# Attention phase on the tensor engine: interleaving of score products, value product and transpose

A Trainium2 kernel in raw Bass, reviewed for correctness before it was run.

## The reference

~~~python
import math
import jax, jax.numpy as jnp
from jax import lax
import numpy as np
D_MODEL = 1024
BATCH = 1
SEQ = 1024
DEPTH = 2
N_MIXERS = 2
N_ATTN_LAYERS = (DEPTH + 1) // 2
N_POOL_LAYERS = DEPTH // 2
EPS = 1e-6
HEAD_DIM = 64
N_HEADS = D_MODEL // (2 * HEAD_DIM)
ATTN_WIDTH = N_HEADS * 2 * HEAD_DIM
Q_BLOCK = 128
NUM_BUCKETS = 32
MAX_EXACT = NUM_BUCKETS // 2
MAX_DISTANCE = 128
POOL_WINDOWS = (2, 4, 8, 16)
N_POOL_GROUPS = len(POOL_WINDOWS)
GROUP_WIDTH = D_MODEL // N_POOL_GROUPS
N_EXPERT_GROUPS = 4
EXPERTS_PER_GROUP = 8
N_EXPERTS = N_EXPERT_GROUPS * EXPERTS_PER_GROUP
TOP_K = 2
EXPERT_FF = D_MODEL // 2
EXPERT_BLOCK = 128
kernel_name = "hybrid_diffattn_pool_hmoe"
def rms_norm(x, gain):
    xf = x.astype(jnp.float32)
    y = xf * lax.rsqrt(jnp.mean(xf * xf, axis=-1, keepdims=True) + EPS)
    return (y * gain.astype(jnp.float32)).astype(x.dtype)
def rel_bucket(dist):
    n = jnp.maximum(dist, 0)
    nf = jnp.maximum(n, 1).astype(jnp.float32)
    large = MAX_EXACT + (jnp.log(nf / MAX_EXACT) / math.log(MAX_DISTANCE / MAX_EXACT)
                         * (NUM_BUCKETS - MAX_EXACT)).astype(jnp.int32)
    large = jnp.minimum(large, NUM_BUCKETS - 1)
    return jnp.where(n < MAX_EXACT, n, large)
def diff_attention(h, w_qkv, q_gain, k_gain, lq1, lk1, lq2, lk2, subln_gain, w_o, rel_bias, lambda_init):
    B, S, _ = h.shape
    qkv = h @ w_qkv
    q, k, v = jnp.split(qkv, 3, axis=-1)
    q = rms_norm(q.reshape(B, S, N_HEADS, 2, HEAD_DIM), q_gain) * (HEAD_DIM ** -0.5)
    k = rms_norm(k.reshape(B, S, N_HEADS, 2, HEAD_DIM), k_gain)
    v = v.reshape(B, S, N_HEADS, 2 * HEAD_DIM)
    lam = (jnp.exp(jnp.sum(lq1.astype(jnp.float32) * lk1.astype(jnp.float32)))
           - jnp.exp(jnp.sum(lq2.astype(jnp.float32) * lk2.astype(jnp.float32))) + lambda_init)
    n_blk = S // Q_BLOCK
    qb = q.reshape(B, n_blk, Q_BLOCK, N_HEADS, 2, HEAD_DIM).transpose(1, 0, 2, 3, 4, 5)
    k_pos = jnp.arange(S)
    def one_block(args):
        qi, bi = args
        q_pos = bi * Q_BLOCK + jnp.arange(Q_BLOCK)
        dist = q_pos[:, None] - k_pos[None, :]
        bias = rel_bias.astype(jnp.float32)[rel_bucket(dist)].transpose(2, 0, 1)
        logits = jnp.einsum('bqhcd,bkhcd->bhcqk', qi, k).astype(jnp.float32) + bias[None, :, None]
        logits = jnp.where((dist >= 0)[None, None, None], logits, -jnp.inf)
        p = jax.nn.softmax(logits, axis=-1)
        a = p[:, :, 0] - lam * p[:, :, 1]
        return jnp.einsum('bhqk,bkhe->bqhe', a.astype(v.dtype), v)
    o = lax.map(one_block, (qb, jnp.arange(n_blk)))
    o = o.transpose(1, 0, 2, 3, 4).reshape(B, S, N_HEADS, 2 * HEAD_DIM)
    o = rms_norm(o, subln_gain) * (1.0 - lambda_init)
    return o.reshape(B, S, ATTN_WIDTH) @ w_o
def multiscale_pool(h, w_in, w_group, w_out, scale):
    B, S, _ = h.shape
    u = (h @ w_in).reshape(B, S, N_POOL_GROUPS, GROUP_WIDTH)
    uf = u.astype(jnp.float32)
    csum = jnp.cumsum(uf, axis=1)
    pos1 = jnp.arange(1, S + 1)
    outs = []
    for g, w in enumerate(POOL_WINDOWS):
        c = csum[:, :, g]
        shifted = jnp.pad(c, ((0, 0), (w, 0), (0, 0)))[:, :S]
        cnt = jnp.minimum(pos1, w).astype(jnp.float32)[None, :, None]
        outs.append((c - shifted) / cnt - uf[:, :, g])
    pooled = jnp.stack(outs, axis=2).astype(h.dtype)
    mixed = jnp.einsum('bsgc,gce->bsge', pooled, w_group).reshape(B, S, D_MODEL)
    return (mixed @ w_out) * scale
def routed_experts(xf, expert, weight, w_gate, w_up, w_down):
    T, D = xf.shape
    A = T * TOP_K
    e_flat = expert.reshape(A)
    tok = jnp.arange(A, dtype=jnp.int32) // TOP_K
    wt = weight.reshape(A)
    order = jnp.argsort(e_flat)
    e_sorted = e_flat[order]
    counts = jnp.bincount(e_flat, length=N_EXPERTS)
    padded = (counts + EXPERT_BLOCK - 1) // EXPERT_BLOCK * EXPERT_BLOCK
    pad_end = jnp.cumsum(padded)
    pad_start = pad_end - padded
    start = jnp.cumsum(counts) - counts
    dest = pad_start[e_sorted] + jnp.arange(A) - start[e_sorted]
    n_blocks = -(-A // EXPERT_BLOCK) + N_EXPERTS
    P = n_blocks * EXPERT_BLOCK
    slot_tok = jnp.full((P,), T, jnp.int32).at[dest].set(tok[order])
    slot_w = jnp.zeros((P,), jnp.float32).at[dest].set(wt[order])
    block_expert = jnp.minimum(
        jnp.searchsorted(pad_end, jnp.arange(n_blocks) * EXPERT_BLOCK, side='right'), N_EXPERTS - 1)
    x_pad = jnp.concatenate([xf, jnp.zeros((1, D), xf.dtype)], axis=0)
    xb = x_pad[slot_tok].reshape(n_blocks, EXPERT_BLOCK, D)
    def expert_block(args):
        xe, e = args
        return (jax.nn.silu(xe @ w_gate[e]) * (xe @ w_up[e])) @ w_down[e]
    yb = lax.map(expert_block, (xb, block_expert)).reshape(P, D)
    out = jnp.zeros((T + 1, D), jnp.float32).at[slot_tok].add(yb.astype(jnp.float32) * slot_w[:, None])
    return out[:T].astype(xf.dtype)
def hier_moe(h, wg1, bg1, wg2, bg2, w_gate, w_up, w_down):
    B, S, D = h.shape
    T = B * S
    xf = h.reshape(T, D)
    g_prob = jax.nn.softmax((xf @ wg1).astype(jnp.float32) + bg1.astype(jnp.float32), axis=-1)
    gp, gidx = lax.top_k(g_prob, 1)
    e_logit = ((xf @ wg2).astype(jnp.float32) + bg2.astype(jnp.float32)).reshape(T, N_EXPERT_GROUPS, EXPERTS_PER_GROUP)
    e_sel = jnp.take_along_axis(e_logit, gidx[:, :, None], axis=1)[:, 0]
    ev, eidx = lax.top_k(e_sel, TOP_K)
    weight = jax.nn.softmax(ev, axis=-1) * gp
    expert = gidx * EXPERTS_PER_GROUP + eidx
    return routed_experts(xf, expert, weight, w_gate, w_up, w_down).reshape(B, S, D)
def setup_inputs(seed: int = 0) -> dict:
    key = jax.random.key(seed)
    ks = jax.random.split(key, 32)
    f32 = jnp.float32
    nrm = lambda k, shp, s: jax.random.normal(k, shp, f32) * s
    nA, nP, L = N_ATTN_LAYERS, N_POOL_LAYERS, DEPTH
    return {
        "x": nrm(ks[0], (BATCH, SEQ, D_MODEL), 1.0),
        "rel_bias": nrm(ks[1], (NUM_BUCKETS, N_HEADS), 0.5),
        "attn_norm": 1.0 + nrm(ks[2], (nA, D_MODEL), 0.05),
        "w_qkv": nrm(ks[3], (nA, D_MODEL, 3 * ATTN_WIDTH), D_MODEL ** -0.5),
        "q_gain": 1.0 + nrm(ks[4], (nA, HEAD_DIM), 0.05),
        "k_gain": 1.0 + nrm(ks[5], (nA, HEAD_DIM), 0.05),
        "lambda_q1": nrm(ks[6], (nA, HEAD_DIM), 0.1),
        "lambda_k1": nrm(ks[7], (nA, HEAD_DIM), 0.1),
        "lambda_q2": nrm(ks[8], (nA, HEAD_DIM), 0.1),
        "lambda_k2": nrm(ks[9], (nA, HEAD_DIM), 0.1),
        "subln_gain": 1.0 + nrm(ks[10], (nA, 2 * HEAD_DIM), 0.05),
        "w_o": nrm(ks[11], (nA, ATTN_WIDTH, D_MODEL), ATTN_WIDTH ** -0.5),
        "pool_norm": 1.0 + nrm(ks[12], (nP, D_MODEL), 0.05),
        "pool_w_in": nrm(ks[13], (nP, D_MODEL, D_MODEL), D_MODEL ** -0.5),
        "pool_w_group": nrm(ks[14], (nP, N_POOL_GROUPS, GROUP_WIDTH, GROUP_WIDTH), GROUP_WIDTH ** -0.5),
        "pool_w_out": nrm(ks[15], (nP, D_MODEL, D_MODEL), D_MODEL ** -0.5),
        "pool_scale": 1.0 + nrm(ks[16], (nP, D_MODEL), 0.1),
        "ffn_norm": 1.0 + nrm(ks[17], (L, D_MODEL), 0.05),
        "router_group_w": nrm(ks[18], (L, D_MODEL, N_EXPERT_GROUPS), D_MODEL ** -0.5),
        "router_group_b": nrm(ks[19], (L, N_EXPERT_GROUPS), 0.01),
        "router_expert_w": nrm(ks[20], (L, D_MODEL, N_EXPERTS), D_MODEL ** -0.5),
        "router_expert_b": nrm(ks[21], (L, N_EXPERTS), 0.01),
        "w_gate": nrm(ks[22], (L, N_EXPERTS, D_MODEL, EXPERT_FF), D_MODEL ** -0.5),
        "w_up": nrm(ks[23], (L, N_EXPERTS, D_MODEL, EXPERT_FF), D_MODEL ** -0.5),
        "w_down": nrm(ks[24], (L, N_EXPERTS, EXPERT_FF, D_MODEL), EXPERT_FF ** -0.5),
    }
def reference(x, rel_bias, attn_norm, w_qkv, q_gain, k_gain, lambda_q1, lambda_k1, lambda_q2, lambda_k2,
              subln_gain, w_o, pool_norm, pool_w_in, pool_w_group, pool_w_out, pool_scale,
              ffn_norm, router_group_w, router_group_b, router_expert_w, router_expert_b,
              w_gate, w_up, w_down):
    for i in range(DEPTH):
        j = i // N_MIXERS
        if i % N_MIXERS == 0:
            lambda_init = 0.8 - 0.6 * math.exp(-0.3 * i)
            h = rms_norm(x, attn_norm[j])
            x = x + diff_attention(h, w_qkv[j], q_gain[j], k_gain[j], lambda_q1[j], lambda_k1[j],
                                   lambda_q2[j], lambda_k2[j], subln_gain[j], w_o[j], rel_bias, lambda_init)
        else:
            h = rms_norm(x, pool_norm[j])
            x = x + multiscale_pool(h, pool_w_in[j], pool_w_group[j], pool_w_out[j], pool_scale[j])
        h = rms_norm(x, ffn_norm[i])
        x = x + hier_moe(h, router_group_w[i], router_group_b[i], router_expert_w[i], router_expert_b[i],
                         w_gate[i], w_up[i], w_down[i])
    return x
_drawn_inputs = setup_inputs
def setup_inputs(seed=0):
    import zlib
    import numpy as np
    out = dict(_drawn_inputs(seed))
    spreads = {}
    factors = {'lambda_k2': 3.072, 'router_group_b': 3.118, 'router_expert_b': 3.358}
    for name, (base, spread) in spreads.items():
        noise = np.random.default_rng([zlib.crc32(name.encode()), seed]).standard_normal(out[name].shape)
        drawn = base * np.exp(spread * noise) if base else spread * noise
        out[name] = __import__('jax').numpy.asarray(drawn.astype(out[name].dtype))
    for name, factor in factors.items():
        out[name] = (out[name] * factor).astype(out[name].dtype)
    return out
~~~

## The kernel before

This version passed the check below.

Parts that the change does not touch are left out, as marked.

~~~python
import math
from contextlib import ExitStack
import numpy as np
import concourse.bass as bass
from concourse import mybir
D = 1024
S = 1024
P = 128
NT = S // P
KD = D // P
HEADS = 8
HD = 64
WINDOWS = (2, 4, 8, 16)
PAD = max(WINDOWS)
GROUPS, PER_GROUP = 4, 8
NE = GROUPS * PER_GROUP
FF = D // 2
KF = FF // P
BANK = 512
EPS = 1e-6
LAMBDA_INIT = 0.8 - 0.6 * math.exp(-0.3 * 0)
BIG = 3.0e38
MASKED = -1.0e30
IDX0 = 64.0
NO_SLOT = 1 << 20
BUCKETS = 32
RING = 3
LINE = 3 * P - 1
# ... lines 29 to 35 left out
C_END = C_FLIP + P
# ... lines 37 to 60 left out
def hybrid_trunk_kernel(nc, t, out):
    f32, i32 = mybir.dt.float32, mybir.dt.int32
    ALU, ACT, AX = mybir.AluOpType, mybir.ActivationFunctionType, mybir.AxisListType
    ds = bass.ds
    ctx = ExitStack()
    with ctx:
        def sb(name, shape, dt=f32):
            return ctx.enter_context(nc.sbuf_tensor(name, shape, dt))
        def sem(name):
            return ctx.enter_context(nc.semaphore(name))
        def dram(name, shape, dt=f32):
            return nc.dram_tensor(name, shape, dt, kind="Internal")
# ... lines 73 to 78 left out
        PAIR_BUFS = 4
# ... lines 80 to 140 left out
        UW = PAD + S
# ... lines 142 to 173 left out
        psum = ctx.enter_context(nc.psum_tensor("psum", [P, 8 * BANK], f32))
# ... lines 175 to 188 left out
        NORMS = ["attn", "ffn0", "pool", "ffn1"]
        PAIRS = NT // 2
# ... lines 191 to 228 left out
        N_PARAMS = 18
        CREDITS = [(s, 1) for s in (qk_ssq, qk_ready)]
        for m in moe_of:
            CREDITS += [(m.y_kept, 3), (m.turned, 1)]
        PH = ["attn_norm", "qkv", "attention", "projection", "moe0", "pool", "moe1"]
# ... lines 234 to 247 left out
        def _(sp):
# ... lines 249 to 282 left out
            for n in range(2, 6):
                sp.wait_ge(qkv_mm, NT * (n - 1))
                load_wqkv(n)
            after_phase(sp, "qkv")
            sp.wait_ge(line_stored, 16)
            sp.dma_start(strip_flipped, bass.AP(tensor=line_dram, offset=0, ap=[[1, P], [LINE + 1, HEADS], [1, 2 * P]])
                         ).then_inc(strip_in, 16)
            sp.wait_ge(strip_turned, 1)
            sp.dma_start(wo, t["w_o"][0].rearrange("(k p) n -> p k n", p=P)).then_inc(wo_in, 16)
            def router(l):
                sp.dma_start(w_router[:, :, 0:GROUPS], t["router_group_w"][l].rearrange("(k p) n -> p k n", p=P)
                             ).then_inc(router_in, 16)
                sp.dma_start(w_router[:, :, GROUPS:], t["router_expert_w"][l].rearrange("(k p) n -> p k n", p=P)
                             ).then_inc(router_in, 16)
                sp.dma_start(b_router[:, 0:GROUPS], row_of(t["router_group_b"], GROUPS, l * GROUPS)
                             ).then_inc(router_in, 16)
                sp.dma_start(b_router[:, GROUPS:], row_of(t["router_expert_b"], NE, l * NE)).then_inc(router_in, 16)
                rows = normed_dram[l].rearrange("(t p) d -> p t d", p=P)
                n0 = PAIRS * NORMS.index(f"ffn{l}")
                for i in range(NT):
                    sp.wait_ge(norm_rows_ready[i % 2], n0 + i // 2 + 1)
                    sp.dma_start(rows[:, i, :], normed[i % 2]).then_inc(stored[i % 2], 16)
            def moe(l, before):
                m, once = moe_of[l], l + 1
                after_phase(sp, before)
                def load_weights(e, b, k):
                    src = (t["w_gate"], t["w_up"], t["w_down"])[k][l]
                    src = src[ds(e, 1)].rearrange("a (k p) n -> p (a k) n", p=P) if not isinstance(e, int) else \
                        src[e].rearrange("(k p) n -> p k n", p=P)
                    sp.dma_start(wslot[b][k], src).then_inc(w_in_sem[k][b], 16)
                sp.wait_ge(clear_ready, once)
                sp.dma_start(slots_dram[l].ap().rearrange("(p a) b -> p (a b)", p=P), no_slots
                             ).then_inc(table_cleared, 16)
                for e, k in ((0, 0), (0, 1), (0, 2), (1, 0), (1, 1)):
                    load_weights(e, e, k)
                sp.wait_ge(tabled, 16 * 2 * NT * once)
                sp.dma_start(slot_all, slots_dram[l].ap().rearrange("(j p e) b -> p j (e b)", p=P, e=NE)
                             ).then_inc(table_in, 16)
                load_weights(1, 1, 2)
                sp.wait_ge(lists, once)
                first = [NE // RING * l + (l if j < NE % RING else 0) for j in range(RING)]
                sp.wait_ge(m.rows_in, 16)
                load_weights(2, 2, 0)
                load_weights(2, 2, 1)
                sp.wait_ge(w_in_sem[0][2], 16 * (first[2] + 1))
                load_weights(2, 2, 2)
                def next_expert(e, b, turn_of_slot):
                    before, prev = (b - 1) % RING, turn_of_slot - (b == 0)
                    in_flight = [(before, 1, prev), (before, 2, prev), (b, 0, turn_of_slot)]
                    tiles_through = sp.value_load(meta[0:1, ds(e - 2, 1), 1:2], min_val=1, max_val=64)
                    products_through = sp.to_reg(tiles_through * KF)
                    landed = [sp.to_reg(16 * (first[slot] + turn_ + 1)) for slot, _, turn_ in in_flight]
                    for k in range(3):
                        slot, kind, _ = in_flight[k]
                        sp.wait_ge(w_in_sem[kind][slot], landed[k])
                        if k == 0:
                            sp.wait_ge(m.gate_up, products_through)
                        if k == 2:
                            sp.wait_ge(m.down, tiles_through)
                        load_weights(e, b, k)
                with sp.Fori(1, NE // RING) as er:
                    for b in range(RING):
                        next_expert(er * RING + b, b, er)
                for b in range(NE % RING):
                    next_expert(NE // RING * RING + b, b, NE // RING)
            def load_w_in(half):
                sp.dma_start(w_in[:, :, BANK * half:BANK * (half + 1)],
                             t["pool_w_in"][0].rearrange("(k p) n -> p k n", p=P)[:, :, BANK * half:BANK * (half + 1)]
                             ).then_inc(w_in_in[half], 16)
            def pairs_in(l):
                m = moe_of[l]
                tiles = sp.value_load(total[0:1, 0:1], min_val=1, max_val=64)
                sp.wait_ge(m.scattered, tiles * 16 + 48)
                pairs = expert_out_dram[l].rearrange("(t p k) d -> p t k d", p=P, k=2)
                ahead = PAIR_BUFS - 1
                for i in range(NT + ahead):
                    b = i % PAIR_BUFS
                    if PAIR_BUFS <= i < NT:
                        sp.wait_ge(pair_used[b], NT // PAIR_BUFS * l + i // PAIR_BUFS)
                    if i < NT:
                        sp.dma_start(y_pair[b], pairs[:, i]).then_inc(pair_in[b], 16)
                    if l == 0 and i in (PAIR_BUFS - 1, NT - 1):
                        load_w_in(i // PAIR_BUFS)
                    if l == 1 and i >= ahead:
                        store_out(i - ahead)
            def store_out(i):
                sp.wait_ge(pair_used[i % PAIR_BUFS], (NT + i) // PAIR_BUFS + 1)
                sp.dma_start(out[0].rearrange("(t p) d -> p t d", p=P)[:, i, :], x[:, i, :]).then_inc(out_stored, 16)
            after_phase(sp, "attention")
            router(0)
            moe(0, "projection")
            after_phase(sp, "moe0")
            pairs_in(0)
            sp.dma_start(w_grp, t["pool_w_group"][0].rearrange("g (k p) n -> p (g k) n", p=P)).then_inc(pool_in, 16)
            sp.dma_start(w_out, t["pool_w_out"][0].rearrange("(k p) n -> p k n", p=P)).then_inc(pool_in, 16)
            sp.dma_start(scale_row, row_of(t["pool_scale"], D)).then_inc(pool_in, 16)
            sp.wait_ge(pooled, KD)
            router(1)
            moe(1, "pool")
            after_phase(sp, "moe1")
            pairs_in(1)
            sp.wait_ge(out_stored, 16 * NT)
        def norm_act(act, name, i, scratch):
            n = NT * NORMS.index(name) + i
            if n >= 1:
                act.wait_ge(norm_ssq, n)
            nc.scalar.activation(scratch, x[:, i, :], ACT.Square, accum_out=x_ssq[:, i:i + 1]).then_inc(norm_ssq, 1)
            act.wait_ge(norm_ssq, n + 1)
            nc.scalar.activation(x_std[:, i:i + 1], x_ssq[:, i:i + 1], ACT.Sqrt, bias=eps_t, scale=1.0 / D
                                 ).then_inc(norm_std, 1)
        def norm_rows(dve, link, name, i, dst):
            n0, b = NORMS.index(name), i % 2
            dve.wait_ge(norm_std, NT * n0 + i + 1)
            link(nc.vector.reciprocal(x_rstd[:, i:i + 1], x_std[:, i:i + 1]))
            if PAIRS * n0 + i // 2 >= 1:
                dve.wait_ge(norm_turned[b], PAIRS * n0 + i // 2)
            if name[:3] == "ffn" and i >= 2:
                dve.wait_ge(stored[b], 16 * (PAIRS * int(name[3]) + i // 2))
            nc.vector.tensor_scalar(dst[b], x[:, i, :], x_rstd[:, i:i + 1], None, ALU.mult
                                    ).then_inc(norm_rows_ready[b], 1)
        def norm_turn(pe, name, i, src, bank_of):
            n0, b = PAIRS * NORMS.index(name), i % 2
            pe.wait_ge(norm_rows_ready[b], n0 + i // 2 + 1)
            if bank_of(0) == bank_of(1) and i >= 1:
                pe.wait_ge(norm_kept[1 - b], n0 + (i - 1) // 2 + 1)
            elif i >= 2:
                pe.wait_ge(norm_kept[b], n0 + i // 2)
            turn(lambda k: src[b][:, P * k:P * (k + 1)], bank_of(b), KD, norm_turned[b])
        def norm_keep(dve, name, i, bank_of, dst, gain):
            b = i % 2
            dve.wait_ge(norm_turned[b], PAIRS * NORMS.index(name) + i // 2 + 1)
            nc.vector.tensor_tensor(out=dst, in0=bank(bank_of(b), 2).rearrange("p (k q) -> p k q", k=KD),
                                    in1=gain.unsqueeze(2).to_broadcast([P, KD, P]), op=ALU.mult
                                    ).then_inc(norm_kept[b], 1)
        def attn_banks(b):
            return 2 * b
        def ffn_banks(b):
            return 6
        def pool_banks(b):
            return 4 + 2 * b
        def turn(src, dst_bank, n, done):
            for k in range(n):
                last = nc.tensor.transpose(psum[:, BANK * dst_bank + P * k:BANK * dst_bank + P * (k + 1)],
                                           src(k), ident)
            last.then_inc(done, 1)
        @block.tensor
        def _(pe):
            pe.wait_ge(first_params_in, 32)
            for i in range(NT):
                norm_turn(pe, "attn", i, attn_normed, attn_banks)
            pe.wait_ge(params_in, 16 * N_PARAMS)
            pe.wait_ge(rel_in, 16)
            pe.wait_ge(rel_zeroed, 3)
            nc.tensor.matmul(bank(6)[:, 0:LINE + 1], rel, line_in, start=True, stop=True).then_inc(line_psum, 1)
            end_phase(pe, "attn_norm")
            def qkv_unit(ch, i, u, clear):
                pe.wait_ge(*clear)
                for k in range(KD):
                    last = nc.tensor.matmul(bank(i % 2), hT[:, k, P * i:P * (i + 1)], wqkv_ring[ch][:, k, :],
                                            start=k == 0, stop=k == KD - 1)
                last.then_inc(qkv_mm, 1)
                return last
            def qk_turn(i, u):
                pe.wait_ge(qk_ready, u + 1 + 1)
                if i >= 0:
                    turn(lambda k: qk_rows[i % 2].rearrange("p a b -> p (a b)")[:, P * k:P * (k + 1)],
                         4 + i % 2, 4, qk_turned)
            with pe.Fori(0, 2) as np_:
                for s in range(2):
                    pe.wait_ge(wqkv_in[s], 16 * np_ + 16)
                    for i in range(NT):
                        u = 16 * np_ + 8 * s + i
                        if i < 2:
                            pe.wait_ge(qk_ready, 16 * np_ + 8 * s + 1)
                        else:
                            pe.wait_ge(qk_ready, u - 1 + 1)
                        for k in range(KD):
                            last = nc.tensor.matmul(bank(i % 2), hT[:, k, P * i:P * (i + 1)], wqkv_ring[s][:, k, :],
                                                    start=k == 0, stop=k == KD - 1)
                        last.then_inc(qkv_mm, 1)
                        if i >= 1:
                            qk_turn(i - 1, u - 1)
                    qk_turn(NT - 1, 16 * np_ + 8 * s + NT - 1)
            for s in range(2):
                pe.wait_ge(wqkv_in[s], 16 * 3)
                for i in range(NT):
                    uv = 8 * s + i
                    if uv >= 2:
                        pe.wait_ge(v_kept, uv - 1)
                    for k in range(KD):
                        last = nc.tensor.matmul(bank(i % 2), hT[:, k, P * i:P * (i + 1)], wqkv_ring[s][:, k, :],
                                                start=k == 0, stop=k == KD - 1)
                    last.then_inc(qkv_mm, 1)
            end_phase(pe, "qkv")
            score_bank, turn_bank, av_bank = (0, 2), 4, (6, 7)
            pe.wait_ge(strip_in, 16)
            for n in range(4):
                last = nc.tensor.matmul(bank(n), const[:, C_FLIP:], strip_flipped[:, 2 * n:2 * n + 2, :],
                                        start=True, stop=True)
            last.then_inc(strip_turned, 1)
            def att_scores(hp, s, qb, first_use):
                st = 16 * hp + 8 * s + qb
                if qb == 0:
                    pe.wait_ge(staged[s], 2 * hp + 2)
                for c in range(2):
                    if not first_use:
                        pe.wait_ge(exped[c], st)
                    width = P * (qb + 1)
                    for w0 in range(0, width, BANK):
                        w = min(BANK, width - w0)
                        last = nc.tensor.matmul(psum[:, BANK * score_bank[c] + w0:BANK * score_bank[c] + w0 + w],
                                                q_head[s][HD * c:HD * (c + 1), P * qb:P * (qb + 1)],
                                                k_head[s][HD * c:HD * (c + 1), w0:w0 + w], start=True, stop=True)
                    last.then_inc(scores[c], 1)
            def att_av(h, qb, st, par, bank_used):
                pe.wait_ge(p_kept, st + 1)
                if bank_used:
                    pe.wait_ge(o_kept, st - 1)
                for kt in range(qb + 1):
                    last = nc.tensor.matmul(psum[:, BANK * av_bank[par]:BANK * av_bank[par] + P], probT[:, kt, :],
                                            v[:, kt, ds(h * P, P)] if not isinstance(h, int) else
                                            v[:, kt, P * h:P * (h + 1)],
                                            start=kt == 0, stop=kt == qb)
                last.then_inc(av_done, 1)
            def att_turn(qb, st, par, turned_before):
                pe.wait_ge(combined, st + 1)
                if turned_before:
                    pe.wait_ge(p_kept, st)
                turn(lambda k: prob0[par][:, P * k:P * (k + 1)], turn_bank, qb + 1, p_turned)
            def att_pe(hp, first):
                for k in range(16):
                    s, qb = divmod(k, 8)
                    att_scores(hp, s, qb, first and k == 0)
                    if not (first and k < 2):
                        kk = k - 2
                        h = 2 * hp + kk // 8
                        att_av(h, kk % 8, 16 * hp + kk, kk % 2, not (first and k < 4))
                    if not (first and k < 1):
                        kk = k - 1
                        att_turn(kk % 8, 16 * hp + kk, kk % 2, not (first and k < 2))
            pe.wait_ge(strip_kept, 1)
            att_pe(0, True)
            with pe.Fori(1, 4) as hp:
                att_pe(hp, False)
            att_av(7, 6, 62, 0, True)
            att_turn(7, 63, 1, True)
            att_av(7, 7, 63, 1, True)
            end_phase(pe, "attention")
            LOGIT_BANK = 2
            def mixer_out(l, src, weights, ready):
                n0 = PAIRS * NORMS.index(f"ffn{l}")
                for i in range(NT + 2):
                    if l == 0 and i + 1 < NT:
                        turn_o(i + 1)
                    if i < NT:
                        ready(i)
                        for half in range(2):
                            n = 2 * i + half
                            if n >= 2:
                                pe.wait_ge(mixer_added, 2 * NT * l + n - 1)
                            for k in range(KD):
                                last = nc.tensor.matmul(bank(half), src(i, k), weights[:, k, BANK * half:
                                                                                       BANK * (half + 1)],
                                                        start=k == 0, stop=k == KD - 1)
                            last.then_inc(mixer_mm, 1)
                    if 1 <= i <= NT:
                        norm_turn(pe, f"ffn{l}", i - 1, normed, ffn_banks)
                    if i >= 2:
                        j = i - 2
                        if j == 0:
                            pe.wait_ge(router_in, 64 * (l + 1))
                        pe.wait_ge(norm_kept[j % 2], n0 + j // 2 + 1)
                        if j >= 1:
                            pe.wait_ge(biased[(j - 1) % 2], PAIRS * l + (j - 1) // 2 + 1)
                        for k in range(KD):
                            last = nc.tensor.matmul(bank(LOGIT_BANK)[:, 0:GROUPS + NE], rT[j % 2][:, k, :],
                                                    w_router[:, k, :], start=k == 0, stop=k == KD - 1)
                        last.then_inc(logits[j % 2], 1)
            def turn_o(i):
                pe.wait_ge(on_ready, i + 1)
                if i >= 1:
                    pe.wait_ge(oT_kept, i)
                turn(lambda k: o_normed[i % 2][:, k, :], 4, KD, o_turned)
            pe.wait_ge(wo_in, 16)
            turn_o(0)
            mixer_out(0, lambda i, k: oT[i % 2][:, k, :], wo, lambda i: pe.wait_ge(oT_kept, i + 1))
            end_phase(pe, "projection")
            def moe(l):
                m, once = moe_of[l], l + 1
                pe.wait_ge(masks, once)
                nc.tensor.matmul(psum[:, 3072:3072 + 256], tri, t256[3].rearrange("p a b -> p (a b)"),
                                 start=True, stop=True)
                nc.tensor.matmul(psum[:, 3584:3584 + 256], ones[:], t256[3].rearrange("p a b -> p (a b)"),
                                 start=True, stop=True).then_inc(ranks, 1)
                GATE, UP, TURN, DOWN = 0, 2, 4, 6
                def turn_rows(g1):
                    pe.wait_ge(m.rows_in, 16 * g1)
                    turn(lambda k: x_rows[:, P * k:P * (k + 1)], TURN, KD, m.turned)
                pe.wait_ge(lists, once)
                turn_rows(1)
                def expert(e, b, turn_of_slot):
                    wg, wu, wd = wslot[b]
                    loaded = NE // RING * l + (l if b < NE % RING else 0) + turn_of_slot + 1
                    tiles = pe.value_load(meta[0:1, ds(e, 1), 0:1], min_val=1, max_val=8)
                    before = pe.value_load(meta[0:1, ds(e, 1), 1:2], min_val=0, max_val=64)
                    with pe.Fori(0, tiles) as j:
                        g = before + j
                        for k in range(2):
                            pe.wait_ge(w_in_sem[k][b], 16 * loaded)
                        pe.wait_ge(m.xT_kept, g + 1)
                        for f in range(KF):
                            if f >= 2:
                                pe.wait_ge(m.hidden, KF * g + f - 1)
                            for w, at in ((wg, GATE + f % 2), (wu, UP + f % 2)):
                                for k in range(KD):
                                    last = nc.tensor.matmul(psum[:, BANK * at:BANK * at + P],
                                                            w[:, k, P * f:P * (f + 1)], xT[:, k, :],
                                                            start=k == 0, stop=k == KD - 1)
                            last.then_inc(m.gate_up, 1)
                        turn_rows(g + 2)
                        pe.wait_ge(w_in_sem[2][b], 16 * loaded)
                        pe.wait_ge(m.hidden, KF * g + KF)
                        pe.wait_ge(m.y_kept, 2 * g + 3)
                        for half in range(2):
                            for f in range(KF):
                                last = nc.tensor.matmul(bank(DOWN + half), hiddenT[:, f, :],
                                                        wd[:, f, BANK * half:BANK * (half + 1)],
                                                        start=f == 0, stop=f == KF - 1)
                        last.then_inc(m.down, 1)
                with pe.Fori(0, NE // RING) as er:
                    for b in range(RING):
                        expert(er * RING + b, b, er)
                for b in range(NE % RING):
                    expert(NE // RING * RING + b, b, NE // RING)
                end_phase(pe, f"moe{l}")
            moe(0)
            n0 = PAIRS * NORMS.index("pool")
            def u_product(n):
                half, c = divmod(n, KD)
                if c == 0:
                    for b in range(2):
                        pe.wait_ge(norm_kept[b], n0 + 2 * half + 2)
                if n in (0, KD // 2):
                    pe.wait_ge(w_in_in[2 * n // KD], 16)
                if n >= 4:
                    pe.wait_ge(u_kept, n - 3)
                for k in range(KD):
                    last = nc.tensor.matmul(bank(n % 4), w_in[:, k, P * c:P * (c + 1)],
                                            hT[:, k, BANK * half:BANK * (half + 1)],
                                            start=k == 0, stop=k == KD - 1)
                last.then_inc(u_mm, 1)
            for i in range(NT):
                norm_turn(pe, "pool", i, normed, pool_banks)
                if i >= 4:
                    u_product(i - 4)
            for n in range(4, 2 * KD):
                u_product(n)
            pe.wait_ge(pool_in, 48)
            n = 0
            for g in range(len(WINDOWS)):
                pe.wait_ge(pooled, 2 * g + 2)
                for ec in range(2):
                    for half in range(2):
                        if n >= 2:
                            pe.wait_ge(mix_kept, n - 1)
                        for kc in range(2):
                            last = nc.tensor.matmul(bank(4 + n % 2), w_grp[:, 2 * g + kc, P * ec:P * (ec + 1)],
                                                    uT[:, 2 * g + kc, PAD + BANK * half:PAD + BANK * (half + 1)],
                                                    start=kc == 0, stop=kc == 1)
                        last.then_inc(mix_mm, 1)
                        n += 1
            mixer_out(1, lambda i, k: mixedT[:, k, P * i:P * (i + 1)], w_out,
                      lambda i: pe.wait_ge(mix_kept, 16) if i == 0 else None)
            end_phase(pe, "pool")
            moe(1)
        @block.scalar
        def _(act):
            act.wait_ge(rel_zeroed, 3)
            for i in range(NT):
                act.wait_ge(x_in[i // 2], 16)
                norm_act(act, "attn", i, attn_square)
            act.wait_ge(lam_sums, 1)
            nc.scalar.activation(lam_t[:, 2:4], lam_t[:, 0:2], ACT.Exp).then_inc(lam_exp, 1)
            end_phase(act, "attn_norm")
            with act.Fori(0, 2) as np_:
                for k in range(16):
                    u = 16 * np_ + k
                    act.wait_ge(qkv_mm, u + 1)
                    act.wait_ge(qk_ssq, u + 1)
                    nc.scalar.activation(qk_square.rearrange("p a b -> p (a b)"), bank(k % 2), ACT.Square
                                         ).then_inc(qk_sq, 1)
                    act.wait_ge(qk_ssq, u + 1 + 1)
                    nc.scalar.activation(std, ssq, ACT.Sqrt, bias=eps_t, scale=1.0 / HD).then_inc(qk_std, 1)
            act.wait_ge(line_stored, 16)
            for n in range(16):
                act.wait_ge(qkv_mm, 32 + n + 1)
                nc.scalar.activation(v[:, n % 8, BANK * (n // 8):BANK * (n // 8 + 1)], bank(n % 2), ACT.Copy
                                     ).then_inc(v_kept, 1)
            end_phase(act, "qkv")
            def att_exp(hp, k, c, first):
                st, par, width = 16 * hp + k, k % 2, P * (k % 8 + 1)
                act.wait_ge(maxed[c], st + 1)
                if not (first and k < 2) and c == 0:
                    act.wait_ge(p_turned, st - 1)
                if not (first and k < 1) and c == 1:
                    act.wait_ge(combined, st)
                nc.scalar.activation((prob0[par] if c == 0 else prob1)[:, 0:width],
                                     psum[:, BANK * 2 * c:BANK * 2 * c + width], ACT.Exp,
                                     bias=neg_max[:, par, c:c + 1], accum_out=sums[:, par, c:c + 1]
                                     ).then_inc(exped[c], 1)
            def att_keep(st, qb, first):
                act.wait_ge(p_turned, st + 1)
                if not first:
                    act.wait_ge(av_done, st)
                nc.scalar.activation(probT[:, 0:qb + 1, :].rearrange("p a b -> p (a b)"),
                                     psum[:, BANK * 4:BANK * 4 + P * (qb + 1)], ACT.Copy).then_inc(p_kept, 1)
            def att_act(hp, first):
                for k in range(16):
                    for c in range(2):
                        att_exp(hp, k, c, first)
                    if not (first and k < 1):
                        att_keep(16 * hp + k - 1, (k - 1) % 8, first and k < 2)
            att_act(0, True)
            with act.Fori(1, 4) as hp:
                att_act(hp, False)
            att_keep(63, 7, False)
            end_phase(act, "attention")
            for i in range(-2, NT):
                j = i + 2
                if j < NT:
                    if j >= 1:
                        act.wait_ge(o_ssq, j)
                    nc.scalar.activation(o_square, o_rows[:, :, P * j:P * (j + 1)], ACT.Square).then_inc(o_sq, 1)
                    act.wait_ge(o_ssq, j + 1)
                    nc.scalar.activation(std, ssq, ACT.Sqrt, bias=eps_t, scale=1.0 / P).then_inc(o_std, 1)
                if i >= 0:
                    act.wait_ge(mixer_added, 2 * i + 2)
                    norm_act(act, "ffn0", i, square)
# ... lines 721 to 759 left out
        def _(dve):
# ... lines 761 to 804 left out
            def att_prep(hp, k, c, al):
                st, s, qb = 16 * hp + k, k // 8, k % 8
                near = P * min(qb + 1, 2)
                end = BANK * 2 * c + P * (qb + 1)
                dve.wait_ge(scores[c], st + 1)
                h = 2 * hp + s
# ... lines 811 to 814 left out
                nc.vector.tensor_reduce(out=neg_max[:, k % 2, c:c + 1], in_=psum[:, BANK * 2 * c:end], axis=AX.X,
                                        op=ALU.max, negate=True).then_inc(maxed[c], 1)
            def att_combine(st, par, qb, al):
                for c in range(2):
                    dve.wait_ge(exped[c], st + 1)
                al(nc.vector.reciprocal(rsum[:, par, :], sums[:, par, :]))
                al(nc.vector.tensor_scalar(coef[:, par:par + 1], sums[:, par, 0:1], rsum[:, par, 1:2], neg_lam,
                                           ALU.mult, ALU.mult))
                w = P * (qb + 1)
                nc.vector.scalar_tensor_tensor(out=prob0[par][:, 0:w], in0=prob1[:, 0:w], scalar=coef[:, par:par + 1],
                                               in1=prob0[par][:, 0:w], op0=ALU.mult, op1=ALU.add
                                               ).then_inc(combined, 1)
            def att_out(h, st, par, qb):
                dve.wait_ge(av_done, st + 1)
                dst = (o_rows[:, h, P * qb:P * (qb + 1)] if isinstance(h, int) else
                       o_rows[:, ds(h, 1), P * qb:P * (qb + 1)].rearrange("p a b -> p (a b)"))
                nc.vector.tensor_scalar(dst, psum[:, BANK * (6 + par):BANK * (6 + par) + P], rsum[:, par, 0:1], None,
                                        ALU.mult).then_inc(o_kept, 1)
            def att_dve(hp, first, al):
                for k in range(16):
                    att_prep(hp, k, 0, al)
                    if not (first and k < 1):
                        att_combine(16 * hp + k - 1, (k - 1) % 2, (k - 1) % 8, al)
                    att_prep(hp, k, 1, al)
                    if not (first and k < 2):
                        kk = k - 2
                        att_out(2 * hp + kk // 8, 16 * hp + kk, kk % 2, kk % 8)
# ... lines 842 to 870 left out
            def mixer_out(l):
                name = f"ffn{l}"
                for i in range(NT + 2):
                    if l == 0 and i + 2 < NT:
                        o_norm(i + 2)
                    if l == 0 and i + 1 < NT:
                        keep_o(i + 1)
                    if i < NT:
# ... lines 879 to 1058 left out
        def _(pool):
# ... lines 1060 to 1064 left out
            end_phase(pool, "qkv")
            def stage_pair(hp, first):
                for s in range(2):
                    h = 2 * hp + s
                    if not first:
                        pool.wait_ge(scores[1], NT * (h - 1))
                    for dst, head in ((q_head[s], h), (k_head[s], h + HEADS)):
# ... lines 1072 to 1145 left out
_INS = ["x", "rel_bias", "attn_norm", "w_qkv", "q_gain", "k_gain", "lambda_q1", "lambda_k1", "lambda_q2",
# ... lines 1147 to 1149 left out
def kernel(**inputs):
# ... lines 1151 to 1160 left out
    for name, a in given.items():
        arrays[f"in_{name}"] = a
        aps[name] = nc.dram_tensor(f"in_{name}", a.shape, _mybir.dt.from_np(a.dtype), kind="ExternalInput").ap()
    out = nc.dram_tensor("out", (1, S, D), _mybir.dt.float32, kind="ExternalOutput").ap()
# ... lines 1165 to 1168 left out
~~~

## The change

The tensor engine's attention loop now issues the first component's scores for block k, then the value product for block k-2, then the second component's scores, then the transpose for block k-1. `att_scores` takes a `comps` tuple so each component can be issued separately, and the staging wait stays with component 0. The vector and scalar engines can start on component 0 before component 1's scores are issued.

~~~diff
--- before.py
+++ after.py
@@ -479,13 +479,13 @@
             for n in range(4):
                 last = nc.tensor.matmul(bank(n), const[:, C_FLIP:], strip_flipped[:, 2 * n:2 * n + 2, :],
                                         start=True, stop=True)
             last.then_inc(strip_turned, 1)
-            def att_scores(hp, s, qb, first_use):
+            def att_scores(hp, s, qb, first_use, comps):
                 st = 16 * hp + 8 * s + qb
-                if qb == 0:
+                if qb == 0 and comps == (0,):
                     pe.wait_ge(staged[s], 2 * hp + 2)
-                for c in range(2):
+                for c in comps:
                     if not first_use:
                         pe.wait_ge(exped[c], st)
                     width = P * (qb + 1)
                     for w0 in range(0, width, BANK):
@@ -511,13 +511,14 @@
                 turn(lambda k: prob0[par][:, P * k:P * (k + 1)], turn_bank, qb + 1, p_turned)
             def att_pe(hp, first):
                 for k in range(16):
                     s, qb = divmod(k, 8)
-                    att_scores(hp, s, qb, first and k == 0)
+                    att_scores(hp, s, qb, first and k == 0, (0,))
                     if not (first and k < 2):
                         kk = k - 2
                         h = 2 * hp + kk // 8
                         att_av(h, kk % 8, 16 * hp + kk, kk % 2, not (first and k < 4))
+                    att_scores(hp, s, qb, first and k == 0, (1,))
                     if not (first and k < 1):
                         kk = k - 1
                         att_turn(kk % 8, 16 * hp + kk, kk % 2, not (first and k < 2))
             pe.wait_ge(strip_kept, 1)
~~~

## The check

The check is the build for the chip, then a run in the instruction-level simulator with its race detector on. The run must end, and the outputs must be finite and agree with the reference within bounds. The ways it can end:

A. it passes
B. a data race: two accesses to the same memory (SBUF, PSUM or DRAM) that nothing orders, a PSUM bank conflict among them
C. a semaphore race: a wait that different increments can meet, or an increment or clear that is not ordered with a wait and can change what the wait sees
D. deadlock or hang: instructions wait on each other for ever, whether the build finds the cycle, the simulator stops, or the run times out
E. NaN or inf turns up in an output or on the way
F. wrong values: finite, but they differ from the reference by more than the check allows
G. a read of memory that was never written or still holds another tile's data, or an access out of bounds
H. the build refuses the kernel: no space, an operand or instruction that the hardware rules do not allow, or a check of the builder such as low-precision accumulation
I. the chip stops the program with an error

## The review, before the run

Below, k is the global block number `st`. The edit only reorders PE instructions; semaphore totals, addresses and operands stay the same. What could break is a cycle of waits, or an ordering that held only because both score products came before `att_av`.

**Deadlock, steady state.** PE step k is now S(k,0), AV(k-2), S(k,1), T(k-1).
- S(k,0) waits `exped[0]` >= k, which is exp(k-1,0).
- AV(k-2) waits `p_kept` >= k-1. That is keep(k-2), which ACT issues in step k-1 after exp(k-1,1).
- exp(k-1,1) needs `maxed[1]` >= k, from S(k-1,1), and `combined` >= k-1. Keep(k-2) needs `p_turned` >= k-1, from T(k-2), and `av_done` >= k-2, from AV(k-3). All the PE work named is in step k-1.
- Hence the new position of AV needs nothing from S(k,1).
- AV's `o_kept` >= k-3 is out(k-4), which DVE issues in step k-2.
- S(k,1) waits `exped[1]` >= k, which is exp(k-1,1), already implied by the keep(k-2) wait.
- T(k-1) waits `combined` >= k. DVE issues combine(k-1) after prep(k,0), which needs only S(k,0), and before prep(k,1). No cycle.

**First trip and loop boundary.** For k = 0 and 1 of `att_pe(0, True)` there is no AV, so the old order remains. At k = 2, AV(0) needs keep(0), which needs T(0) and exp(1,1); both depend only on PE step 1. In `Fori(1, 4)` at k = 0, kk = -2 gives head 2hp-1, block 6, st 16hp-2, as before. The tail AV(62), T(63), AV(63) is untouched.

**Score banks.** Component 0 uses banks 0-1 and component 1 uses 2-3. Each keeps its own guard, `pe.wait_ge(exped[c], st)`, and `exped[c]` follows `maxed[c]`, so DVE's in-place work and reduction are also behind it. On the first use, `strip_kept` covers banks 0-3 for both calls. `last.then_inc(scores[c], 1)` stays inside the component loop, giving one increment per component per block.

**q_head and k_head.** The staging wait is skipped only for `comps == (1,)`; PE has passed it before S(k,0) in the same stream. Pool overwrites after `scores[1]` >= NT*(h-1), meaning all 8 blocks of head h-2. S(k,1) still follows S(k,0), so component 0's reads remain covered. For hp = 1, s = 0 the value is 8, reached at k = 7; PE needs the new stage at k = 16. For s = 1 it is 16, reached at k = 15 and needed at k = 24.

**probT.** Keep(k-1) overwrites it after `av_done` >= k-1, so AV(k-2) has finished. AV(k-2) reads it behind `p_kept`.

**AV banks 6 and 7.** AV(k-2) overwrites the bank read by out(k-4), guarded by `o_kept`. The accumulation group is contiguous and in its own bank, so neither score product disturbs its written-bits.

**Weaker implication.** `av_done` for AV(k-2) no longer implies S(k,1). Its waiters in view are keep (probT reuse) and `att_out` (bank 6 or 7). Neither touches banks 2-3, and DVE has already waited on `scores[1]` in prep(k,1).

**prob0, prob1, neg_max, sums.** prob0 reuse is held by `p_turned` >= k-1 and prob1 by `combined` >= k. neg_max is held per component through `scores[c]` after `exped[c]`. sums[par] is held through T(k-2), which waited on combine(k-2). All are unaffected by the move.

**Turn bank 4-5.** T(k-1) still waits `p_kept` >= k-1.

**Build and numerics.** Shapes, slices and matmul flags are identical. The register expression for `st` was already needed again by `att_turn`, so its lifetime does not grow. Every call of `att_scores` in the PE block passes the new argument.

The place deserving least trust is Pool's staging in the elided lines, since it takes `scores[1]` as proof that both components' reads are done. PE program order still supports that.

Chances: A 94, B 2, C 1, D 1.5, E 0.2, F 0.5, G 0.3, H 0.4, I 0.1.

Forecast: A

## The result

The version passed the check.

## An earlier try

An earlier version of this change failed with a data race:

~~~text
RaceCondition: Single-core race (core 0)
WRITE(small) without proper synchronization with prior op READ(small) which is DVE instruction #184, but this WRITE is only synchronized with DVE instructions through #183.
Prior Instruction I-5586 : DVE TensorScalarPtr wait:S[av_done]>=1 out=[dt.float32@arena_set+16384:[[51328, 128], [1, 128]]] in=[dt.float32@psum_set+3072:[[4096, 128], [1, 128]], dt.float32@small_set+40:[[88, 128], [1, 1]]] op0=AluOpType.mult reverse0=False op1=AluOpType.bypass reverse1=False apply_transpose=False is_tensor_scalar_addr=False is_scalar_tensor_tensor=False is_tensor_tensor_scan=False negate_second_output=False  update:S[o_kept]++1
Current Instruction I-5589 : DVE Reciprocal wait:S[exped1]>=3 out=[dt.float32@small_set+40:[[88, 128], [1, 2]]] in=[dt.float32@small_set+36:[[88, 128], [1, 2]]]  update:S[att_link]++1
~~~

From that version to this one:

~~~diff
--- before.py
+++ after.py
@@ -474,23 +474,23 @@
                                                 start=k == 0, stop=k == KD - 1)
                     last.then_inc(qkv_mm, 1)
             end_phase(pe, "qkv")
             score_bank, turn_bank, av_bank = (0, 2), 4, (6, 7)
             pe.wait_ge(strip_in, 16)
             for n in range(4):
                 last = nc.tensor.matmul(bank(n), const[:, C_FLIP:], strip_flipped[:, 2 * n:2 * n + 2, :],
                                         start=True, stop=True)
             last.then_inc(strip_turned, 1)
-            def att_scores(hp, s, qb, first_use):
+            def att_scores(hp, s, qb, first_use, comps):
                 st = 16 * hp + 8 * s + qb
-                if qb == 0:
+                if qb == 0 and comps == (0,):
                     pe.wait_ge(staged[s], 2 * hp + 2)
-                for c in range(2):
+                for c in comps:
                     if not first_use:
                         pe.wait_ge(exped[c], st)
                     width = P * (qb + 1)
                     for w0 in range(0, width, BANK):
                         w = min(BANK, width - w0)
                         last = nc.tensor.matmul(psum[:, BANK * score_bank[c] + w0:BANK * score_bank[c] + w0 + w],
                                                 q_head[s][HD * c:HD * (c + 1), P * qb:P * (qb + 1)],
                                                 k_head[s][HD * c:HD * (c + 1), w0:w0 + w], start=True, stop=True)
                     last.then_inc(scores[c], 1)
@@ -506,23 +506,24 @@
                 last.then_inc(av_done, 1)
             def att_turn(qb, st, par, turned_before):
                 pe.wait_ge(combined, st + 1)
                 if turned_before:
                     pe.wait_ge(p_kept, st)
                 turn(lambda k: prob0[par][:, P * k:P * (k + 1)], turn_bank, qb + 1, p_turned)
             def att_pe(hp, first):
                 for k in range(16):
                     s, qb = divmod(k, 8)
-                    att_scores(hp, s, qb, first and k == 0)
+                    att_scores(hp, s, qb, first and k == 0, (0,))
                     if not (first and k < 2):
                         kk = k - 2
                         h = 2 * hp + kk // 8
                         att_av(h, kk % 8, 16 * hp + kk, kk % 2, not (first and k < 4))
+                    att_scores(hp, s, qb, first and k == 0, (1,))
                     if not (first and k < 1):
                         kk = k - 1
                         att_turn(kk % 8, 16 * hp + kk, kk % 2, not (first and k < 2))
             pe.wait_ge(strip_kept, 1)
             att_pe(0, True)
             with pe.Fori(1, 4) as hp:
                 att_pe(hp, False)
             att_av(7, 6, 62, 0, True)
             att_turn(7, 63, 1, True)
@@ -826,21 +827,21 @@
                                                ).then_inc(combined, 1)
             def att_out(h, st, par, qb):
                 dve.wait_ge(av_done, st + 1)
                 dst = (o_rows[:, h, P * qb:P * (qb + 1)] if isinstance(h, int) else
                        o_rows[:, ds(h, 1), P * qb:P * (qb + 1)].rearrange("p a b -> p (a b)"))
                 nc.vector.tensor_scalar(dst, psum[:, BANK * (6 + par):BANK * (6 + par) + P], rsum[:, par, 0:1], None,
                                         ALU.mult).then_inc(o_kept, 1)
             def att_dve(hp, first, al):
                 for k in range(16):
+                    att_prep(hp, k, 0, al)
                     if not (first and k < 1):
                         att_combine(16 * hp + k - 1, (k - 1) % 2, (k - 1) % 8, al)
-                    att_prep(hp, k, 0, al)
                     att_prep(hp, k, 1, al)
                     if not (first and k < 2):
                         kk = k - 2
                         att_out(2 * hp + kk // 8, 16 * hp + kk, kk % 2, kk % 8)
             al = Link(dve, att_link)
             att_dve(0, True, al)
             assert al.n == 16 * 4 - 2
             with dve.Fori(1, 4) as hp:
                 al = Link(dve, att_link, hp * 64 - 2)
~~~

## Which parts matter

Each of these was run through the same check:

- the change without its part at lines 520 to 520 (from `if not (first and k < 1):`) of the kernel before: deadlocked ("DeadlockException: Deadlock detected! / simulate(): machine quiescent with 23 timeline(s) still parked — deadlock: /   core 0 I-1104: parked on DeviceAcquire { device: Engine { engine: PE, component: WAIT_STAGE }, role: OTHER, parts: DeviceParts { mask: 65535, mode: 0 } }")

## Why

**The tensor engine's new order closes no cycle.** In step k it is now scores(k,0), value product (k-2), scores(k,1), transpose (k-1).
- The value product waits `pe.wait_ge(p_kept, st + 1)` with st = k-2. `att_act` issues that keep in step k-1, after both exps of block k-1, so it needs nothing from scores(k,1).
- Its `o_kept` wait asks for block k-4, which the vector engine issues in its step k-2.
- The transpose waits `combined` >= k. The vector engine runs `att_prep(hp, k, 0, al)` first, whose printed wait asks for scores(k,0), and then combines block k-1.

**The score banks keep their guard.** `pe.wait_ge(exped[c], st)` stays in front of each component's products. `last.then_inc(scores[c], 1)` stays inside the loop over `comps`, so each component still gets one increment per block.

**The second call carries a needed count.** Without the insertion at line 520 the check deadlocked. In code order, the vector engine in step 0 does prep(0,0), then prep(0,1), which waits `dve.wait_ge(scores[c], st + 1)` for `scores[1]` >= 1. Nothing increments that semaphore any more. The tensor engine passes scores(0,0) and scores(1,0), then reaches transpose(0), which waits `combined` >= 1. Combine(0) lies in vector step 1, behind the stuck prep(0,1). The message shows a quiescent machine with parked timelines; the instruction it names cannot be tied to one of these lines.

**Component 0 must stay first.** Pool restages heads behind `pool.wait_ge(scores[1], NT * (h - 1))`. That vouches for component 0's reads of `q_head` and `k_head` only because scores(k,0) precede scores(k,1) in one stream. With the two calls swapped, the count could be reached while component 0's reads of a head's last block were still to come. Not run.

**`rsum` is held by the vector engine's own order.** `att_out` reads `rsum[:, par, 0:1]`, and the combine two blocks later overwrites the same parity. The earlier try raced exactly there. The reader waits `av_done` >= 1, so it is out(0), issued in step 2. The writer waits `exped1` >= 3, so it is the reciprocal of combine(2), in step 3.

In that try, step 3 began with the combine, directly after out(0). `exped[1]` >= 3 proves prep(2,1)'s reduction finished, through `maxed[1]`. That is the vector instruction just before out(0), which fits "only synchronized with DVE instructions through #183" against a reader numbered 184.

In the passing order prep(3,0) stands between them. It appears to contain a linked instruction: the assertion `al.n == 16 * 4 - 2` gives 62, of which 15 combines take 30, leaving 32 for the 32 preps. A wait on that link would cover out(0) as well.

By the two diffs, the earlier try differs from the kernel before only in where the combine stands on the vector engine. The kernel before passed, so that line's position decides the race. The split on the tensor engine was not in that try, so it did not cause the race.

**Not settled.** The body of `Link` and lines 811 to 814 are left out, so the link's wait is inferred from the count and from the reciprocal feeding the next instruction. The split combined with the earlier vector order was not run. No run shows whether the change is faster.

## On a chip

Nothing shown ran on a chip. The Trainium skill's page "PSUM — Partial Sum Buffer" says two engines in the same bank and quadrant at once raise an error, reads against reads included; by the code, the products that changed places touch banks 2, 3, 6 and 7 behind the same semaphores as before. Whether the earlier try's unordered `rsum` overwrite would give wrong values on silicon is not shown.

## The review in hindsight

The forecast was right. The deciding step was "Hence the new position of AV needs nothing from S(k,1)", together with the observation that combine(k-1) comes "after prep(k,0), which needs only S(k,0), and before prep(k,1)". Both follow from printed waits. The increment count it gave for `scores[c]` is what the run without the second call bears out.

There is one real flaw. The list "prob0, prob1, neg_max, sums" leaves out `rsum`, which `att_out` reads one step before the combine of the same parity rewrites it. That is where the earlier try raced. Both lines are printed: `al(nc.vector.reciprocal(rsum[:, par, :], sums[:, par, :]))` and the `tensor_scalar` in `att_out`. No cross-engine wait between them is visible, so the safety appears to rest on a linked instruction in the `att_prep` that stands between. The change leaves that vector order alone, so the conclusion held, but this buffer deserved a line more than Pool's staging did.

## What to carry to other kernels

When work is reordered on one engine, list every small per-parity buffer and find the semaphore that puts its last read before its next write, even where both are on the same engine. The earlier try shows that moving one call on an engine can leave such a pair unordered. When a helper is split into several calls, count each semaphore's increments per trip; the run without the second call deadlocked on a count that never came.
